# A change to a kernel

A Trainium2 kernel in Tile. Each change is traced through the code before it is run; then its result is given, and at the end why.

## The inputs

From the reference program:

~~~python
D_MODEL = 1024
BATCH = 1
SEQ = 512
DEPTH = 1
DA_HEADS = 4
DA_HEAD_DIM = 64
DA_V_DIM = 2 * DA_HEAD_DIM
DA_QK_WIDTH = DA_HEADS * 2 * DA_HEAD_DIM
DA_WIDTH = DA_HEADS * DA_V_DIM
Q_BLOCK = 128
HB_HEADS = 4
HB_HEAD_DIM = 64
HB_WIDTH = HB_HEADS * HB_HEAD_DIM
MAX_NEG_LOGIT = 80.0
GC_HEADS = 4
GC_KEY_DIM = 32
GC_VAL_DIM = 64
GC_KEY_WIDTH = GC_HEADS * GC_KEY_DIM
GC_WIDTH = GC_HEADS * GC_VAL_DIM
GC_GATE_RANK = 16
GC_GATE_NORMALIZER = 16.0
CHUNK = 64
N_BRANCH = 3
D_FF = 4 * D_MODEL
N_MOD = 6
EPS = 1e-6
IN_SIZES = (DA_QK_WIDTH, DA_QK_WIDTH, DA_WIDTH,
            HB_WIDTH, HB_WIDTH, HB_WIDTH, HB_WIDTH, HB_WIDTH,
            GC_KEY_WIDTH, GC_KEY_WIDTH, GC_WIDTH, GC_WIDTH,
            GC_GATE_RANK, GC_GATE_RANK,
            N_BRANCH * D_MODEL)
D_IN = (2 * DA_QK_WIDTH + DA_WIDTH + 5 * HB_WIDTH + 2 * GC_KEY_WIDTH + 2 * GC_WIDTH
        + 2 * GC_GATE_RANK + N_BRANCH * D_MODEL)
kernel_name = "hybrid_diffattn_hgrn2_gla_encoder"
def setup_inputs(seed: int = 0) -> dict:
    key = jax.random.key(seed)
    ks = jax.random.split(key, 21)
    nrm = lambda k, shape, scale: jax.random.normal(k, shape, jnp.float32) * scale
    gain = lambda k, shape: 1.0 + 0.05 * jax.random.normal(k, shape, jnp.float32)
    return {
        "x": nrm(ks[0], (BATCH, SEQ, D_MODEL), 1.0),
        "c": nrm(ks[1], (BATCH, D_MODEL), 1.0),
        "ada_w": nrm(ks[2], (DEPTH, D_MODEL, N_MOD * D_MODEL), 0.5 * D_MODEL ** -0.5),
        "ada_b": nrm(ks[3], (DEPTH, N_MOD * D_MODEL), 0.02),
        "norm_mix_g": gain(ks[4], (DEPTH, D_MODEL)),
        "norm_mlp_g": gain(ks[5], (DEPTH, D_MODEL)),
        "w_in": nrm(ks[6], (DEPTH, D_MODEL, D_IN), D_MODEL ** -0.5),
        "diff_lambda": nrm(ks[7], (DEPTH, 4, DA_HEAD_DIM), 0.1),
        "diff_subln_g": gain(ks[8], (DEPTH, DA_V_DIM)),
        "hgrn_lb_logits": nrm(ks[9], (DEPTH, 2, HB_WIDTH), 0.1),
        "hgrn_norm_g": gain(ks[10], (DEPTH, HB_HEAD_DIM)),
        "gla_gate_w2": nrm(ks[11], (DEPTH, 2, GC_GATE_RANK, GC_KEY_WIDTH), GC_GATE_RANK ** -0.5),
        "gla_gate_b": nrm(ks[12], (DEPTH, 2, GC_KEY_WIDTH), 0.1),
        "gla_norm_g": gain(ks[13], (DEPTH, GC_VAL_DIM)),
        "w_up_a": nrm(ks[14], (DEPTH, DA_WIDTH, D_MODEL), DA_WIDTH ** -0.5),
        "w_up_b": nrm(ks[15], (DEPTH, HB_WIDTH, D_MODEL), HB_WIDTH ** -0.5),
        "w_up_c": nrm(ks[16], (DEPTH, GC_WIDTH, D_MODEL), GC_WIDTH ** -0.5),
        "w_out": nrm(ks[17], (DEPTH, D_MODEL, D_MODEL), D_MODEL ** -0.5),
        "mlp_w1": nrm(ks[18], (DEPTH, D_MODEL, D_FF), D_MODEL ** -0.5),
        "mlp_w2": nrm(ks[19], (DEPTH, D_FF, D_MODEL), D_FF ** -0.5),
        "final_norm_g": gain(ks[20], (D_MODEL,)),
    }
def setup_inputs(seed=0):
    import zlib
    import numpy as np
    out = dict(_drawn_inputs(seed))
    spreads = {}
    factors = {'norm_mix_g': 3.859,
     'diff_lambda': 4.482,
     'diff_subln_g': 43.869,
     'hgrn_norm_g': 8.0,
     'gla_gate_w2': 3.248,
     'gla_gate_b': 8.0,
     'gla_norm_g': 8.0,
     'norm_mlp_g': 8.0}
    for name, (base, spread) in spreads.items():
        noise = np.random.default_rng([zlib.crc32(name.encode()), seed]).standard_normal(out[name].shape)
        drawn = base * np.exp(spread * noise) if base else spread * noise
        out[name] = __import__('jax').numpy.asarray(drawn.astype(out[name].dtype))
    for name, factor in factors.items():
        out[name] = (out[name] * factor).astype(out[name].dtype)
    return out
~~~

## The kernel

This version passes the check below. Parts that the changes do not touch are left out, as marked.

~~~python
from collections import deque
from contextlib import ExitStack, nullcontext
import numpy as np
import concourse.bass as bass
import concourse.tile as tile
from concourse import mybir
from concourse.masks import make_identity
from concourse._compat import with_exitstack
F32 = mybir.dt.float32
F32R = mybir.dt.float32r
U8 = mybir.dt.uint8
AF = mybir.ActivationFunctionType
# ... lines 13 to 15 left out
P = 128
S = 512
D = 1024
KT = D // P
# ... lines 20 to 25 stand in the diff
AQ, AK, AV = 0, 512, 1024
BQ, BFF, BFB, BI, BG = 1536, 1792, 2048, 2304, 2560
# ... lines 28 to 36 left out
@with_exitstack
def tile_trunk(ctx, tc, xT, cols, lam_p, w2blk, ada, slab, wtok, wlr, wck, wcq, wg, watt, wgate, wup_bc, wup_a, wout,
# ... lines 39 to 57 stand in the diff
        return pm.tile([P, S], F32, tag="mm", name=name)
    def ps_lv(name):
        return pl.tile([P, S], F32, tag="lv", name=name)
    def ps_ms(name):
        return pt.tile([P, S], F32, tag="ms", name=name)
    A.preload_act_table_set("natural_log_exp_and_others")
    warm = st("warm", mybir.dt.bfloat16)
    V.memset(warm, 0.0)
# ... lines 66 to 94 stand in the diff
    V.tensor_tensor(cs, C("c", 0, 8), ct, ALU.mult)
    x_t = []
    for k in range(KT):
        t = st(f"x{k}", pool=xp)
        nc.sync.dma_start(t, xT[k])
        x_t.append(t)
    def ada_unit(u, pool=None):
        accs = [sm.tile([P, 256], F32, tag="acc", name=f"acc{u}{i}", bufs=6) for i in range(2)]
        for i in range(2):
            w = (pool or wp).tile([P, 4, 256], F32, tag="wr", name=f"ada{u}{i}", bufs=6 if pool else 4)
            nc.sync.dma_start(w, ada[u, :, 4 * i:4 * i + 4, :])
            for k in range(4):
                kk = 4 * i + k
                acc = accs[k % 2]
                if kk < 2:
                    V.tensor_scalar(acc, w[:, k, :], cs[:, kk:kk + 1], None, ALU.mult)
                else:
                    V.scalar_tensor_tensor(acc, w[:, k, :], cs[:, kk:kk + 1], acc, ALU.mult, ALU.add)
        ps = ps_ms(f"adp{u}")
        for i in range(2):
# ... lines 115 to 120 stand in the diff
        A.activation(L[:, sl], L[:, sl], AF.Exp, scale=-0.5)
        if newton:
            t = st(name + "n", pool=pool)
            V.tensor_tensor(t[:, sl], L[:, sl], L[:, sl], ALU.mult)
            V.scalar_tensor_tensor(t[:, sl], ms[:, sl], EPS, t[:, sl], ALU.add, ALU.mult)
            V.tensor_scalar(t[:, sl], t[:, sl], -0.5, 1.5, ALU.mult, ALU.add)
            V.tensor_tensor(L[:, sl], L[:, sl], t[:, sl], ALU.mult)
        return L
    def split(src, name, pool=None, sl=slice(0, S), hi=None, lo=None, tag="t"):
        if hi is None:
            hi = pool.tile([P, S], F32R, tag=tag, name=name + "h")
            lo = pool.tile([P, S], F32R, tag=tag, name=name + "l")
        A.copy(hi[:, sl], src)
        V.tensor_tensor(lo[:, sl], src, hi[:, sl].bitcast(F32), ALU.subtract)
        return hi, lo
# ... lines 136 to 139 left out
    def pump(n):
        while queue and n > 0:
# ... lines 142 to 144 left out
            except StopIteration:
                queue.popleft()
    def need(gen):
# ... lines 148 to 154 stand in the diff
            lo = (pool or wp).tile(shape, F32R, tag="wl", name=name + "l")
            A.copy(hi, raw)
            (eng or V).tensor_tensor(lo, raw, hi.bitcast(F32), ALU.subtract)
        return hi, lo
    def mm3(ps, wh, wl, xh, xl, first, last):
        T.matmul(ps, wh, xh, start=first, stop=False)
        T.matmul(ps, wh, xl, start=False, stop=False)
        T.matmul(ps, wl, xh, start=False, stop=last)
    def square_sum(ms, src, name, first, last, eng, sls):
# ... lines 164 to 170 stand in the diff
            T.matmul(m[:, sl], onesD, lo[:, sl], start=False, stop=last)
    msx = ps_ms("msx")
    for k in range(KT):
        square_sum([msx], x_t[k], f"sq{k}", k == 0, k == KT - 1, G if k % 3 == 1 else V, [slice(0, S)])
    rx = rstd_of(msx, "rx")
    modc = const.tile([P, 48], F32, name="modc")
# ... lines 177 to 183 stand in the diff
        def first(k):
            ps = ada_unit(k, ad0)
# ... lines 186 to 189 left out
            hf = st(f"hf{k}")
# ... lines 191 to 194 left out
        ws = [first(0)]
        for k in range(KT):
            if k + 1 < KT:
                ws.append(first(k + 1))
            wh, wl = ws[k]
            for u in range(6):
                mm3(slab_ps[u], wh[:, u * P:(u + 1) * P], wl[:, u * P:(u + 1) * P], *hT[k], k == 0, k == KT - 1)
    def proj(src, name):
        wh, wl = weights(src, name, [P, KT, P])
        ps = ps_mm(name + "p")
# ... lines 205 to 208 left out
    def proj_tok(u, evac):
        parts = [weights(wtok[u, :, i * 4:(i + 1) * 4, :], f"wt{u}{i}", [P, 4, 256]) for i in range(2)]
        for t2 in range(2):
            ps = ps_mm(f"tp{u}{t2}")
            for e in range(2):
                t = t2 * 2 + e
                o = ps[:, e * 256:(e + 1) * 256]
                for k in range(KT):
                    wh, wl = (w[:, k % 4, :] for w in parts[k // 4])
                    hh, hl = (h[:, t * P:(t + 1) * P] for h in hT[k])
# ... lines 219 to 224 left out
    def sig_of(ps, name, pool=None):
        m, u = st(name + "m", pool=pool), st(name + "u", pool=pool)
        V.tensor_scalar(m, ps, 40.0, None, ALU.min)
        A.activation(u, m, AF.Exp)
        A.activation(u, u, AF.Ln, bias=one1[:, 0:1])
        G.tensor_tensor(m, m, u, ALU.subtract)
        A.activation(m, m, AF.Exp)
# ... lines 232 to 252 stand in the diff
    A.activation(lamv[:, 0:2], lamv[:, 0:2], AF.Exp)
# ... lines 254 to 274 stand in the diff
    vlp = zs.enter_context(pool_of("vlp", 2))
# ... lines 276 to 282 stand in the diff
    def hg_prep(ps, j, d, pool):
        n = f"hg{j}{d}"
        m, t, la, y, k = (st(n + s, pool=pool) for s in "mtayk")
        lbc, lc1 = lb[:, 2 * d + j:2 * d + j + 1], lb[:, 4 + 2 * d + j:4 + 2 * d + j + 1]
        V.tensor_scalar(m, ps, -80.0, None, ALU.max)
        V.tensor_scalar(t, ps, 40.0, 0.0, ALU.add, ALU.min)
        A.activation(y, m, AF.Exp, scale=-1.0)
        V.tensor_scalar(m, m, -40.0, None, ALU.max)
        V.tensor_scalar(k, y, E40, None, ALU.min)
        A.activation(la, k, AF.Ln, bias=one1[:, 0:1])
        G.tensor_tensor(m, m, la, ALU.add)
        G.tensor_tensor(la, t, la, ALU.subtract)
        A.activation(k, m, AF.Exp, scale=-1.0)
# ... lines 296 to 309 left out
        A.activation(m, m, AF.Exp, scale=-1.0)
        A.activation(la, m, AF.Ln, bias=one1[:, 0:1])
# ... lines 312 to 314 left out
    def scan_tile(n, pool, q, kf, kb, laf, lab, rows, vi, pairs, f_v, npump, done):
        st = lambda name: pool.tile([P, S], F32, tag="t", name=name)
        nh = len(rows)
        step = P // nh
        Pf, X = st(n + "P"), st(n + "X")
# ... lines 320 to 330 left out
        for li, B in enumerate(LEVELS):
# ... lines 332 to 350 left out
        ks = st(n + "ks")
# ... lines 352 to 406 left out
    def level_scores(n, B, ea, eb, rows, step, SC, mask, npump):
        for h, r0 in enumerate(rows):
            ps = ps_lv(f"{n}l{B}h{h}")
            for c in range(4):
                cc = slice(c * P, (c + 1) * P)
# ... lines 412 to 417 left out
    def head_norm(o, n, blk, g, extra, pool, dst):
        sq = st(n + "sq", pool=pool)
        A.activation(sq, o, AF.Square)
        ms = ps_ms(n + "ms")
        T.matmul(ms, blk, sq, start=True, stop=True)
# ... lines 423 to 431 left out
    cp = [ys.enter_context(pool_of(f"cp{i}", 12, "right")) for i in range(2)]
    hg = []
    for j in range(2):
# ... lines 435 to 439 left out
        hg.append((q, kf, kb, laf, lab))
    sg = [None] * 4
# ... lines 442 to 454 stand in the diff
            z = ps_mm(f"glz{d}")
            T.matmul(z, w2b[:, d, :], lr[0:32, :], start=True, stop=True)
            gl[d] = gl_prep(z, d, glp)
            yield
# ... lines 459 to 470 stand in the diff
    glp = cp[0]
    obc = [None] * 4
# ... lines 473 to 483 left out
    def gdone(pr, o):
        need(f_cg[pr])
        obc[2 + pr] = head_norm(o, f"Gn{pr}", blk64, C("g_gl"), sg[2 + pr], cp[0], op)
# ... lines 487 to 493 stand in the diff
    f_av = [later(proj_tok(2 + half, av_evac(half))) for half in range(2)]
    qk = [None] * 4
    def att_proj(hd):
# ... lines 497 to 507 stand in the diff
    scan_tile("G", glp, gl["q"], gl["k"], gl["k"], gl[0], gl[1], (0, 32, 64, 96), 1, (0, 1), f_cv, 2, gdone)
    for g in f_av + f_att:
        need(g)
    zs.close()
# ... lines 512 to 554 left out
    def merge_bc(m):
        ps = yield from proj(wgate[KT + m], f"gb{m}")
        gb = gate_of(ps, f"gbs{m}")
        ps = yield from proj(wgate[2 * KT + m], f"gc{m}")
        gc = gate_of(ps, f"gcs{m}")
        wh, wl = weights(wup_bc[m], f"ubc{m}", [P, 4, P])
        for b, g in ((0, gb), (2, gc)):
            ps = ps_mm(f"up{m}{b}")
# ... lines 563 to 576 stand in the diff
            mod_cols(ps, i, ADA_BLK[2 * u + i])
    for hd in range(4):
# ... lines 579 to 591 left out
        ps = yield from proj(wgate[m], f"ga{m}")
        gas[m] = gate_of(ps, f"gas{m}")
    for m in range(KT):
# ... lines 595 to 597 left out
        wh, wl = weights(wup_a[m], f"ua{m}", [P, 4, P])
        ps = ps_mm(f"upa{m}")
# ... lines 600 to 603 left out
        mh, ml = st(f"mgh{m}", F32R, mp), st(f"mgl{m}", F32R, mp)
        A.mul(mh, part[m], 0.5)
        V.scalar_tensor_tensor(ml, part[m], 0.5, mh.bitcast(F32), ALU.mult, ALU.subtract)
        mg.append((mh, ml))
# ... lines 608 to 732 stand in the diff
    return np.stack([w[:, s:s + n].reshape(-1, P, n).transpose(1, 0, 2) for s in starts])
def layout(x, c, ada_w, ada_b, norm_mix_g, norm_mlp_g, w_in, diff_lambda, diff_subln_g, hgrn_lb_logits, hgrn_norm_g,
           gla_gate_w2, gla_gate_b, gla_norm_g, w_up_a, w_up_b, w_up_c, w_out, mlp_w1, mlp_w2, final_norm_g):
# ... lines 736 to 752 left out
    mcols = [P * m for m in range(KT)]
    s = np.arange(P)
    blk = lambda b: (s[:, None] // b) == (s[None, :] // b)
# ... lines 756 to 761 stand in the diff
        wtok=_units(w, [BI, CV, AV, AV + 256], 256), wlr=_units(w, [CLR])[0], wck=_units(w, [CK])[0],
        wcq=_units(w, [CQ])[0], wg=_units(w, [BG, BG + P, CG, CG + P]),
# ... lines 764 to 771 stand in the diff
    from concourse.bass_utils import run_bass_kernel_spmd
    arrays = {k: np.ascontiguousarray(v) for k, v in layout(**{k: np.asarray(v) for k, v in inputs.items()}).items()}
    nc = bacc.Bacc("TRN2", target_bir_lowering=False, num_devices=1)
# ... lines 775 to 781 stand in the diff
    return np.ascontiguousarray(o.reshape(D, S).T).reshape(1, S, D)
~~~

## The check

Each version is built for the chip and then run in the instruction-level simulator with its race detector on. The run must end, and the outputs must be finite and agree with the reference within bounds. A version can fail by a data race, a semaphore race, a deadlock, NaN or inf, wrong values, a read of memory that it has not written, or a refusal by the build. The simulator fills memory that was never written with NaN and refuses most reads of bytes that still belong to an earlier tile. Tile gives a tile its slot at its first write; tiles of one tag take their slots in the order in which the code first writes them, while other ready work may be reordered; a deadlock over slots is found when the kernel is built. The race detector takes semaphore waits and drains, with what follows from them, as order. Queue order serves between TensorE's matmuls and transposes, except in the row-tile case below; on another engine it does not order a compute instruction's write after an earlier compute instruction's read, whatever the distance. It also counts as data races, when nothing orders them, two engines on one PSUM bank and 32-partition quadrant, reads included; two matmuls from different row tiles of one tiling mode into one bank and quadrant; and two Pool instructions in which different Q7 cores both read or both write the same 16 partitions, the cores being counted from each operand's start partition. A wait on an engine's compute instruction covers its earlier compute instructions. Most reads of SBUF or PSUM bytes last written under another tensor's name are refused, padding included.

## Change 1, to the kernel above

~~~diff
--- before.py
+++ after.py
@@ -20,6 +20,8 @@
 FF = 4096
 EPS = 1e-6
 LEVELS = (64, 32, 16, 8, 4, 2, 1)
+LD_W = LD_E = None
+LD_WM = LD_C = LD_N = LD_H = 200
 E40 = float(np.float32(np.exp(40.0)))
 BIG = 1e38
 LAM_INIT = 0.8 - 0.6 * 1.0
@@ -39,19 +41,21 @@
                w1, w2, negdist, lmask, bmask, outT):
     nc = tc.nc
     V, A, G, T = nc.vector, nc.scalar, nc.gpsimd, nc.tensor
+    def pool_of(name, n, side="left"):
+        return tc.tile_pool(name=name, bufs=n, side=side, reuse_waits="tile")
     const = ctx.enter_context(tc.tile_pool(name="const", bufs=1))
-    hp = ctx.enter_context(tc.tile_pool(name="hp", bufs=16))
     wp = ctx.enter_context(tc.tile_pool(name="wp", bufs=3))
-    gp = ctx.enter_context(tc.tile_pool(name="gp", bufs=7))
     xp = ctx.enter_context(tc.tile_pool(name="xp", bufs=8))
-    op = ctx.enter_context(tc.tile_pool(name="op", bufs=8))
-    vp = ctx.enter_context(tc.tile_pool(name="vp", bufs=4))
-    sm = ctx.enter_context(tc.tile_pool(name="sm", bufs=4))
+    ms_ = ExitStack()
+    c2 = ms_.enter_context(pool_of("c2", 1))
+    hp = ms_.enter_context(pool_of("hp", 16))
+    gp = ms_.enter_context(pool_of("gp", 7))
+    op = ms_.enter_context(pool_of("op", 8))
+    vp = ms_.enter_context(pool_of("vp", 4))
+    sm = ms_.enter_context(pool_of("sm", 4))
     pm = ctx.enter_context(tc.tile_pool(name="pm", bufs=3, space=PSUM))
     pl = ctx.enter_context(tc.tile_pool(name="pl", bufs=3, space=PSUM))
     pt = ctx.enter_context(tc.tile_pool(name="pt", bufs=2, space=PSUM))
-    def pool_of(name, n, side="left"):
-        return tc.tile_pool(name=name, bufs=n, side=side, reuse_waits="tile")
     def st(name, dt=F32, pool=None):
         return (pool or gp).tile([P, S], dt, tag="t", name=name)
     def ps_mm(name):
@@ -66,29 +70,29 @@
     wps = ps_mm("warm")
     for i in range(6):
         T.matmul(wps, warm[:, 0:P], warm, start=True, stop=True)
-    ident = const.tile([P, P], F32, name="ident")
+    ident = c2.tile([P, P], F32, name="ident")
     make_identity(nc, ident)
-    ones = const.tile([P, P], F32, name="ones")
+    ones = c2.tile([P, P], F32, name="ones")
     V.memset(ones, 1.0)
     onesD = const.tile([P, P], F32R, name="onesD")
     V.memset(onesD.bitcast(F32), 1.0 / D)
-    ones128 = const.tile([P, P], F32, name="ones128")
+    ones128 = c2.tile([P, P], F32, name="ones128")
     V.memset(ones128, 1.0 / P)
-    blk64 = const.tile([P, P], F32, name="blk64")
+    blk64 = c2.tile([P, P], F32, name="blk64")
     V.memset(blk64, 0.0)
     V.memset(blk64[0:64, 0:64], 1.0 / 64)
     V.memset(blk64[64:128, 64:128], 1.0 / 64)
     eps = const.tile([P, 1], F32, name="eps")
     V.memset(eps, EPS)
-    one1 = const.tile([P, 1], F32, name="one1")
+    one1 = c2.tile([P, 1], F32, name="one1")
     V.memset(one1, 1.0)
     col = const.tile([P, NCOL], F32, name="col")
     nc.sync.dma_start(col, cols)
     def C(name, i=0, n=1):
         f, w = COLS[name]
         return col[:, f + i:f + i + n]
-    cs = const.tile([P, 8], F32, name="cs")
-    ct = const.tile([P, 8], F32, name="ct")
+    cs = c2.tile([P, 8], F32, name="cs")
+    ct = c2.tile([P, 8], F32, name="ct")
     A.activation(ct, C("c", 0, 8), AF.Exp, scale=-1.0)
     V.tensor_scalar(ct, ct, BIG, 1.0, ALU.min, ALU.add)
     V.reciprocal(ct, ct)
@@ -115,6 +119,13 @@
             for j in range(2):
                 T.matmul(ps[:, 2 * i:2 * i + 2], accs[j][:, i * P:(i + 1) * P], ones[:, 0:2], start=j == 0, stop=j == 1)
         return ps
+    def rstd_into(y, t, ms):
+        A.activation(y, ms, AF.Ln, bias=eps[:, 0:1])
+        A.activation(y, y, AF.Exp, scale=-0.5)
+        V.tensor_tensor(t, y, y, ALU.mult)
+        V.scalar_tensor_tensor(t, ms, EPS, t, ALU.add, ALU.mult)
+        V.tensor_scalar(t, t, -0.5, 1.5, ALU.mult, ALU.add)
+        V.tensor_tensor(y, y, t, ALU.mult)
     def rstd_of(ms, name, sl=slice(0, S), pool=None, newton=False):
         L = st(name + "l", pool=pool)
         A.activation(L[:, sl], ms[:, sl], AF.Ln, bias=eps[:, 0:1])
@@ -148,7 +159,7 @@
         while gen in queue:
             pump(1)
     def weights(src, name, shape, eng=None, pool=None, high=True):
-        with tc.high_priority() if high else nullcontext():
+        with tc.high_priority(LD_W) if high else nullcontext():
             raw = wp.tile(shape, F32, tag="wr", name=name + "r", bufs=4)
             nc.sync.dma_start(raw, src)
             hi = (pool or wp).tile(shape, F32R, tag="wh", name=name + "h")
@@ -164,7 +175,10 @@
         hi, lo, sq = st(name + "h", F32R), st(name + "l", F32R), st(name + "s")
         al = slice(sls[0].start, sls[-1].stop)
         A.activation(hi[:, al], src[:, al], AF.Square)
-        eng.tensor_tensor(sq[:, al], src[:, al], src[:, al], ALU.mult)
+        if eng is A:
+            A.activation(sq[:, al], src[:, al], AF.Square)
+        else:
+            eng.tensor_tensor(sq[:, al], src[:, al], src[:, al], ALU.mult)
         V.tensor_tensor(lo[:, al], sq[:, al], hi[:, al].bitcast(F32), ALU.subtract)
         for m, sl in zip(ms, sls):
             T.matmul(m[:, sl], onesD, hi[:, sl], start=first, stop=False)
@@ -177,7 +191,7 @@
     def mod_cols(ps, i, blk):
         V.tensor_tensor(modc[:, blk:blk + 1], ps[:, 2 * i:2 * i + 1], C("ada_b", blk), ALU.add)
         return modc[:, blk:blk + 1]
-    amix = const.tile([P, 8], F32, name="amix")
+    amix = c2.tile([P, 8], F32, name="amix")
     hT = []
     slab_ps = [ps_mm(f"sl{u}") for u in range(3)] + [ps_lv(f"sl{u + 3}") for u in range(3)]
     with tc.tile_pool(name="ad0", bufs=6, side="right", reuse_waits="tile") as ad0:
@@ -232,21 +246,21 @@
         return m
     def gate_of(ps, name):
         u = st(name)
-        with tc.high_priority():
+        with tc.high_priority(LD_E):
             A.activation(u, ps, AF.Tanh, scale=0.5)
         return u
-    lbw = const.tile([P, 8], F32, name="lbw")
+    lbw = c2.tile([P, 8], F32, name="lbw")
     lg = C("lbl", 0, 4)
     V.tensor_tensor(lbw[:, 0:4], lg, lg, ALU.subtract)
     A.activation(lbw[:, 0:4], lbw[:, 0:4], AF.Exp)
     V.reciprocal(lbw[:, 4:8], lbw[:, 0:4])
     V.tensor_tensor(lbw[:, 0:4], lbw[:, 0:4], lbw[:, 4:8], ALU.mult)
-    lb = const.tile([P, 8], F32, name="lb")
+    lb = c2.tile([P, 8], F32, name="lb")
     V.tensor_tensor(lb[:, 0:4], lbw[:, 0:4], lbw[:, 0:4], ALU.subtract)
     V.tensor_scalar(lb[:, 4:8], lb[:, 0:4], -1.0, 1.0, ALU.mult, ALU.add)
-    lamt = const.tile([P, 256], F32, name="lamt")
+    lamt = c2.tile([P, 256], F32, name="lamt")
     nc.sync.dma_start(lamt, lam_p.partition_broadcast(P))
-    lamv = const.tile([P, 4], F32, name="lamv")
+    lamv = c2.tile([P, 4], F32, name="lamv")
     lv = lamt.rearrange("p (a b d) -> p a b d", a=2, b=2)
     V.tensor_tensor(lv[:, :, 0, :], lv[:, :, 0, :], lv[:, :, 1, :], ALU.mult)
     V.tensor_reduce(lamv[:, 0:2], lv[:, :, 0, :], AX.X, ALU.add)
@@ -254,21 +268,21 @@
     V.tensor_tensor(lamv[:, 2:3], lamv[:, 0:1], lamv[:, 1:2], ALU.subtract)
     neglam = lamv[:, 3:4]
     V.tensor_scalar(neglam, lamv[:, 2:3], LAM_INIT, -1.0, ALU.add, ALU.mult)
-    gsub = const.tile([P, 1], F32, name="gsub")
+    gsub = c2.tile([P, 1], F32, name="gsub")
     V.tensor_scalar(gsub, C("g_sub"), 1.0 - LAM_INIT, None, ALU.mult)
-    gb40 = const.tile([P, 2], F32, name="gb40")
+    gb40 = c2.tile([P, 2], F32, name="gb40")
     V.tensor_scalar(gb40, C("gate_b", 0, 2), 40.0, None, ALU.add)
-    masks = const.tile([P, 7, P], U8, name="masks")
+    masks = c2.tile([P, 7, P], U8, name="masks")
     for i in range(2):
         n = 4 - i
         t = st(f"lm{i}")
         nc.sync.dma_start(t[:, 0:n * P], lmask[:, 4 * i:4 * i + n, :])
         V.tensor_copy(masks[:, 4 * i:4 * i + n, :], t[:, 0:n * P].rearrange("p (l t) -> p l t", l=n))
-    bm = const.tile([P, 3, P], F32, name="bm")
+    bm = c2.tile([P, 3, P], F32, name="bm")
     nc.sync.dma_start(bm, bmask)
-    w2b = const.tile([32, 2, P], F32, name="w2b")
+    w2b = c2.tile([32, 2, P], F32, name="w2b")
     nc.sync.dma_start(w2b, w2blk)
-    nd = const.tile([P, 896], F32, name="nd")
+    nd = c2.tile([P, 896], F32, name="nd")
     nc.sync.dma_start(nd, negdist)
     zs = ExitStack()
     sgp = zs.enter_context(pool_of("sgp", 4))
@@ -276,7 +290,7 @@
     vals = [vlp.tile([P, 4, 256], F32, tag="v", name=f"val{i}") for i in range(2)]
     def v_evac(i):
         def f(t2, ps):
-            with tc.high_priority():
+            with tc.high_priority(LD_E):
                 A.copy(vals[i][:, t2 * 2:t2 * 2 + 2, :], ps.rearrange("p (t v) -> p t v", t=2))
         return f
     c3 = lambda t: t.rearrange("p (c t) -> p c t", c=4)
@@ -442,13 +456,13 @@
     def gsilu(i, src, n):
         ps = yield from proj(src, n)
         sg[i] = st(n + "s", pool=sgp)
-        with tc.high_priority():
+        with tc.high_priority(LD_E):
             A.copy(sg[i], ps)
     gl = {}
     def gl_gates():
         ps = yield from proj(wlr, "clr")
         lr = st("lr")
-        with tc.high_priority():
+        with tc.high_priority(LD_E):
             A.copy(lr[0:32, :], ps[0:32, :])
         yield
         for d in range(2):
@@ -459,12 +473,12 @@
     def gl_key():
         ps = yield from proj(wck, "ck")
         gl["k"] = st("ckv", pool=glp)
-        with tc.high_priority():
+        with tc.high_priority(LD_E):
             A.copy(gl["k"], ps)
     def gl_query():
         ps = yield from proj(wcq, "cq")
         gl["q"] = st("cqv", pool=glp)
-        with tc.high_priority():
+        with tc.high_priority(LD_E):
             A.mul(gl["q"], ps, 32 ** -0.5)
     f_bi = later(proj_tok(0, v_evac(0)))
     f_bg = [later(gsilu(i, wg[i], f"bg{i}")) for i in range(2)]
@@ -487,7 +501,7 @@
     av = [st(f"av{t}", pool=vp) for t in range(4)]
     def av_evac(half):
         def f(t2, ps):
-            with tc.high_priority():
+            with tc.high_priority(LD_E):
                 for e in range(2):
                     A.copy(av[t2 * 2 + e][:, half * 256:(half + 1) * 256], ps[:, e * 256:(e + 1) * 256])
         return f
@@ -497,11 +511,11 @@
         sc = 0.125 * 2.0 ** (2 * (hd + 1))
         ps = yield from proj(watt[hd], f"aq{hd}")
         qh, ql = st(f"qh{hd}", F32R, xp), st(f"ql{hd}", F32R, xp)
-        with tc.high_priority():
+        with tc.high_priority(LD_E):
             A.mul(qh, ps, sc)
             V.scalar_tensor_tensor(ql, ps, sc, qh.bitcast(F32), ALU.mult, ALU.subtract)
         ps = yield from proj(watt[4 + hd], f"ak{hd}")
-        with tc.high_priority():
+        with tc.high_priority(LD_E):
             kh, kl = split(ps, f"k{hd}", xp)
         qk[hd] = (qh, ql, kh, kl)
     f_att = [later(att_proj(0)), later(att_proj(1))]
@@ -563,14 +577,13 @@
             for k in range(2):
                 mm3(ps, wh[:, b + k, :], wl[:, b + k, :], *obc[b + k], k == 0, k == 1)
                 yield
-            with tc.high_priority():
+            with tc.high_priority(LD_E):
                 V.scalar_tensor_tensor(g, g, 1.0, ps, ALU.add, ALU.mult)
         pp = st(f"part{m}", pool=fp)
         G.tensor_tensor(pp, gb, gc, ALU.add)
         part.append(pp)
-        if m < 6:
-            ada_late(8 + 2 * m)
-            ada_late(9 + 2 * m)
+        ada_late(8 + 2 * m)
+        ada_late(9 + 2 * m)
     def ada_late(u):
         ps = ada_unit(u)
         for i in range(2):
@@ -608,125 +621,469 @@
     tc.keep_in_program_order(A.preload_act_table_set("natural_log_exp_and_others"))
     zs.close()
     ys.close()
+    ms_.close()
     gtm = lambda m: modc[:, 16 + m:17 + m]
     amlp = const.tile([P, 8], F32, name="amlp")
     V.scalar_tensor_tensor(amlp, modc[:, 32:40], 1.0, C("g_mlp", 0, 8), ALU.add, ALU.mult)
+    gp = ctx.enter_context(pool_of("gp2", 3))
+    h2p = ctx.enter_context(pool_of("h2p", 4))
+    wp2 = ctx.enter_context(pool_of("wp2", 1))
     HALF = (slice(0, 256), slice(256, 512))
     ALL = slice(0, S)
+    A11, A12, A22, S1, S2, S3, S4, A21 = range(8)
+    H = 256
     x1 = []
     for m in range(KT):
         t = st(f"x1_{m}", pool=xp)
         nc.sync.dma_start(t, xT[m])
         x1.append(t)
-    ms2 = [ps_lv(f"ms2{i}") for i in range(2)]
+    ms2 = [ps_ms(f"ms2{i}") for i in range(2)]
     def out_tile(m, sl, w):
         ps = ps_mm(f"ou{m}{sl.start}")
         for k in range(KT):
             mm3(ps[:, sl], w[0][:, k, :], w[1][:, k, :], mg[k][0][:, sl], mg[k][1][:, sl], k == 0, k == KT - 1)
         V.scalar_tensor_tensor(x1[m][:, sl], ps[:, sl], gtm(m), x1[m][:, sl], ALU.mult, ALU.add)
-    def stat(ms, m, sl):
+    def stat(ms, m, sl, eng=A):
         sls = [h for h in HALF if h.start >= sl.start and h.stop <= sl.stop]
-        square_sum([ms[HALF.index(h)] for h in sls], x1[m], f"q{ms[0].name}{m}{sl.start}", m == 0, m == KT - 1,
-                   G if m < 6 else V, sls)
-    for m in range(6):
+        square_sum([ms[HALF.index(h)] for h in sls], x1[m], f"q{ms[0].name}{m}{sl.start}", m == 0, m == KT - 1, eng, sls)
+    LATE = range(4, KT)
+    for m in range(LATE[0]):
         w = weights(wout[m], f"wo{m}", [P, KT, P])
         out_tile(m, ALL, w)
         if m > 0:
             stat(ms2, m - 1, ALL)
-    with tc.tile_pool(name="lp", bufs=2, reuse_waits="tile") as lp:
-        late = {m: weights(wout[m], f"wo{m}", [P, KT, P], pool=lp) for m in (6, 7)}
-        h2 = [tuple(hp.tile([P, S], F32R, tag="h", name=f"h2{p_}{k}") for p_ in "hl") for k in range(KT)]
-        for i, sl in enumerate(HALF):
-            out_tile(6, sl, late[6])
+    h2 = [[h2p.tile([P, 7, H], F32R, tag="f" + p_, name=f"h2{k}{p_}") for p_ in "hl"] for k in range(4)]
+    a21 = [wp2.tile([P, 4, H], F32R, tag="wt", name="a21" + p_, bufs=2) for p_ in "hl"]
+    ftp, tp, lps = ExitStack(), ExitStack(), ExitStack()
+    fta = ftp.enter_context(pool_of("fta", 4))
+    lp = [lps.enter_context(pool_of(f"lp{side}", 2, side)) for side in ("right", "left")]
+    late = {m: weights(wout[m], f"wo{m}", [P, KT, P], pool=lp[m // 6]) for m in LATE}
+    fa = [fta.tile([P, 2, H], F32, tag="f", name=f"fa{k}") for k in range(4)]
+    fb = []
+    def raw(k, f, n=1):
+        t, f = (fa[k], f) if f < 2 else (fb[k], f - 2)
+        return t[:, f:f + n, :] if n > 1 else t[:, f, :]
+    def parts(k, f, n=1):
+        if f == A21:
+            return [t[:, k, :] for t in a21]
+        return [t[:, f:f + n, :] if n > 1 else t[:, f, :] for t in h2[k]]
+    def hi_of(k, f, n=1, bias=None):
+        if bias is None:
+            A.copy(parts(k, f, n)[0], raw(k, f, n))
+        else:
+            A.activation(parts(k, f, n)[0], raw(k, f, n), AF.Identity, bias=bias)
+    def lo_of(k, f, n=1, bias=None):
+        hi, lo = parts(k, f, n)
+        if bias is None:
+            V.tensor_tensor(lo, raw(k, f, n), hi.bitcast(F32), ALU.subtract)
+        else:
+            V.scalar_tensor_tensor(lo, raw(k, f, n), bias, hi.bitcast(F32), ALU.add, ALU.subtract)
+    shf = lambda k: modc[:, 24 + k:25 + k]
+    shs = const.tile([P, 4], F32, name="shs")
+    V.tensor_tensor(shs, modc[:, 24:28], modc[:, 28:32], ALU.add)
+    def scaled(i, k, f):
+        V.scalar_tensor_tensor(raw(k % 4, f), x1[k][:, HALF[i]], amlp[:, k:k + 1], r2[i], ALU.mult, ALU.mult)
+    def small(name):
+        return gp.tile([P, H], F32, tag="c", name=name, bufs=4)
+    def rstd2(i):
+        r, t = small(f"r2{i}"), small(f"r2t{i}")
+        rstd_into(r, t, ms2[i][:, HALF[i]])
+        r2.append(r)
+    r2 = []
+    for i, sl in enumerate(HALF):
+        for m in LATE:
+            out_tile(m, sl, late[m])
+            if i == 0 and m == LATE[0]:
+                stat(ms2, m - 1, ALL)
+            elif m > LATE[0]:
+                stat(ms2, m - 1, sl)
+        if i == 0:
+            with tc.high_priority(LD_N):
+                stat(ms2, KT - 1, sl)
+                rstd2(i)
+                for k in range(4):
+                    for k2, f in ((k, A11), (k + 4, A12)):
+                        scaled(0, k2, f)
+                        hi_of(k, f, bias=shf(k2))
+                        lo_of(k, f, bias=shf(k2))
+    ring = [0]
+    def split_tiles(shape, name):
+        ring[0] += 1
+        p_ = wx if ring[0] % 4 == 0 else wp
+        return [p_.tile(shape, F32R, tag="w" + e, name=name + e) for e in "hl"]
+    def load(src, shape, name):
+        t = wp.tile(shape, F32, tag="wr", name=name, bufs=4)
+        nc.sync.dma_start(t, src)
+        return t
+    h1 = {}
+    def h1_tile(f):
+        p_ = h1b if f % 16 > 7 else h1a
+        h1[f] = [p_.tile([P, S], F32R, tag="h" + e, name=f"h1{f}{e}") for e in "hl"]
+    class Plain:
+        def __init__(self, u):
+            self.u, self.raw, self.w, self.ps, self.r = u, {}, {}, {}, {}
+        def load(self, j):
+            self.raw[j] = load(w1[self.u, :, 2 * j:2 * j + 2, :], [P, 2, 512], f"w1{self.u}r{j}")
+        def hi(self, j):
+            self.w[j] = split_tiles([P, 2, 512], f"w1{self.u}{j}")
+            A.copy(self.w[j][0], self.raw[j])
+        def lo(self, j):
+            V.tensor_tensor(self.w[j][1], self.raw[j], self.w[j][0].bitcast(F32), ALU.subtract)
+        def prod(self, i, j):
+            if j not in self.ps:
+                self.ps[j] = (ps_lv if j else ps_mm)(f"w1{self.u}p{j}")
+            wh, wl = self.w[j]
+            o = self.ps[j][:, HALF[i]]
+            for k in range(2):
+                for s in range(4):
+                    cc = slice(s * P, (s + 1) * P)
+                    xh, xl = parts(s, (A11, A12)[k] if i == 0 else (A21, A22)[k])
+                    T.matmul(o, wh[:, k, cc], xh, start=k == 0 and s == 0, stop=False, skip_group_check=True)
+                    T.matmul(o, wh[:, k, cc], xl, start=False, stop=False, skip_group_check=True)
+                    T.matmul(o, wl[:, k, cc], xh, start=False, stop=k == 1 and s == 3, skip_group_check=True)
+        def act(self, j):
+            f = 2 * self.u + j
+            h1_tile(f)
+            r = self.r[j] = st(f"r{f}")
+            A.activation(r, self.ps[j], AF.Relu)
+            A.activation(r, r, AF.Square)
+            A.copy(h1[f][0], r)
+        def out(self, j):
+            f = 2 * self.u + j
+            V.tensor_tensor(h1[f][1], self.r[j], h1[f][0].bitcast(F32), ALU.subtract)
+    class Unit:
+        def __init__(self, u):
+            self.u, self.name = u, f"w1{u}"
+            self.raw, self.t, self.w, self.ps, self.cp = {}, {}, {}, {}, {}
+        def load(self, j):
+            self.raw[j] = load(w1[self.u, :, 2 * j:2 * j + 2, :], [P, 2, 512], f"{self.name}r{j}")
+        def b(self, key):
+            return self.raw[int(key[2]) - 1][:, int(key[1]) - 1, :] if key[0] == "B" else self.t[key]
+        def sum(self, key):
+            if key in ("T1", "T3"):
+                t = wp2.tile([P, 2, 512], F32, tag="wt", name=self.name + key, bufs=2)
+                self.t.update({key: t[:, 0, :], {"T1": "T2", "T3": "T4"}[key]: t[:, 1, :]})
+            a, b_ = {"T1": ("B12", "B11"), "T2": ("B22", "T1"), "T3": ("B22", "B12"), "T4": ("B21", "T2")}[key]
+            V.tensor_tensor(self.t[key], self.b(a), self.b(b_), ALU.subtract)
+        def hi(self, key):
+            pair = next(k for k in (("B11", "B21"), ("T1", "T2"), ("T3", "T4"), ("B22",)) if key in k)
+            if key not in self.w:
+                if len(pair) == 2:
+                    ts = split_tiles([P, 2, 512], self.name + key)
+                else:
+                    ts = [vp2.tile([P, 1, 512], F32R, tag="v" + e, name=self.name + key + e) for e in "hl"]
+                self.w.update({k: [t[:, i, :] for t in ts] for i, k in enumerate(pair)})
+            A.copy(self.w[key][0], self.b(key))
+        def lo(self, key):
+            V.tensor_tensor(self.w[key][1], self.b(key), self.w[key][0].bitcast(F32), ALU.subtract)
+        def prod(self, i):
+            key, f, bank = {1: ("B11", A11, "X"), 2: ("B21", A12, "Y"), 3: ("B22", S4, "Z"), 4: ("T4", A22, "X"),
+                            5: ("T1", S1, "Z"), 6: ("T2", S2, "X"), 7: ("T3", S3, "X")}[i]
+            if bank not in self.ps:
+                self.ps[bank] = (ps_mm if bank == "X" else ps_lv)(self.name + bank)
+            ps = self.ps[bank][:, 0:H]
+            wh, wl = self.w[key]
+            for s in range(4):
+                cc = slice(s * P, (s + 1) * P)
+                xh, xl = parts(s, f)
+                T.matmul(ps, wh[:, cc], xh, start=i in (1, 2, 5) and s == 0, stop=False, skip_group_check=True)
+                T.matmul(ps, wh[:, cc], xl, start=False, stop=False, skip_group_check=True)
+                T.matmul(ps, wl[:, cc], xh, start=False, stop=s == 3, skip_group_check=True)
+        def copy(self, key, bank):
+            t = self.cp[key] = small(self.name + key)
+            A.copy(t, self.ps[bank][:, 0:H])
+        def add(self, i, j, bank, key):
+            V.tensor_tensor(self.r[j][:, HALF[i]], self.ps[bank][:, 0:H], self.cp[key], ALU.add)
+        def c11(self):
+            self.r = [st(f"r{2 * self.u + j}") for j in range(2)]
+            self.add(0, 0, "Y", "p1")
+        c22 = lambda self: self.add(1, 1, "X", "p5")
+        c12 = lambda self: self.add(0, 1, "Z", "u2")
+        def c21(self):
+            A.copy(self.r[0][:, HALF[1]], self.ps["X"][:, 0:H])
+        def relu(self, j):
+            V.scalar_tensor_tensor(self.r[j], self.r[j], 0.0, self.r[j], ALU.max, ALU.mult)
+        def act(self, j):
+            f = 2 * self.u + j
+            h1_tile(f)
+            A.copy(h1[f][0], self.r[j])
+        def out(self, j):
+            f = 2 * self.u + j
+            V.tensor_tensor(h1[f][1], self.r[j], h1[f][0].bitcast(F32), ALU.subtract)
+    class Down:
+        def __init__(self, g, m):
+            self.g, self.m, self.name, self.ps = g, m, f"w2{g}{m}", None
+        def load(self):
+            self.raw = load(w2[self.g, self.m], [P, KT, P], self.name + "r")
+        def hi(self):
+            self.w = split_tiles([P, KT, P], self.name)
+            A.copy(self.w[0], self.raw)
+        def lo(self):
+            V.tensor_tensor(self.w[1], self.raw, self.w[0].bitcast(F32), ALU.subtract)
+        def prod(self, ks=range(KT), sl=ALL):
+            if self.ps is None:
+                self.ps = ps_mm(self.name)
+            wh, wl = self.w
+            for k in ks:
+                xh, xl = h1[8 * self.g + k]
+                mm3(self.ps[:, sl], wh[:, k, :], wl[:, k, :], xh[:, sl], xl[:, sl], k == 0, k == KT - 1)
+        def out(self, sl=ALL):
+            x = x1[self.m][:, sl]
+            V.scalar_tensor_tensor(x, self.ps[:, sl], modc[:, 40 + self.m:41 + self.m], x, ALU.mult, ALU.add)
+    def pair_stat(m, sl):
+        hi, lo, sq = (h1a.tile([P, S], d, tag="h" + e, name=f"q{m}{sl.start}{e}")
+                      for e, d in (("h", F32R), ("l", F32R), ("h", F32)))
+        A.activation(hi[:, sl], x1[m][:, sl], AF.Square)
+        A.activation(sq[:, sl], x1[m][:, sl], AF.Square)
+        V.tensor_tensor(lo[:, sl], sq[:, sl], hi[:, sl].bitcast(F32), ALU.subtract)
+        return hi, lo
+    def pair_sum(m, sl, hl):
+        for ms, h in zip(ms3, HALF):
+            if h.start >= sl.start and h.stop <= sl.stop:
+                for i, t in enumerate(hl):
+                    T.matmul(ms[:, h], onesD, t[:, h], start=m == 0 and i == 0, stop=m == KT - 1 and i == 1)
+    plain = [Plain(u) for u in range(4)]
+    unit = {u: Unit(u) for u in range(4, 16)}
+    down = [[Down(g, m) for m in range(KT)] for g in range(4)]
+    with tc.high_priority(LD_WM):
+        for u in plain[:2]:
+            for j in range(2):
+                u.load(j)
+        for i in range(3):
+            plain[i // 2].hi(i % 2)
+            plain[i // 2].lo(i % 2)
+    ET = mybir.EngineType
+    sl = HALF[1]
+    with tc.manual_schedule(engines={ET.PE, ET.DVE, ET.Activation, ET.Pool}):
+        p0, p1, p2, p3 = plain
+        p0.prod(0, 0)
+        stat(ms2, KT - 1, sl)
+        p0.prod(0, 1)
+        rstd2(1)
+        lps.close()
+        h1a = ctx.enter_context(pool_of("h1a", 8, "right"))
+        wx = ctx.enter_context(pool_of("wx", 1, "right"))
+        ftb = ftp.enter_context(pool_of("ftb", 4))
+        fb = [ftb.tile([P, 6, H], F32, tag="f", name=f"fb{k}") for k in range(4)]
+        p1.hi(1)
+        p2.load(0)
+        p2.load(1)
+        def half1(k, f):
+            scaled(1, k + 4 * (f == A22), f)
+            hi_of(k, f, bias=shf(k + 4 * (f == A22)))
+            if late_lo:
+                lo_of(*late_lo.popleft())
+            late_lo.append((k, f, 1, shf(k + 4 * (f == A22))))
+        late_lo = deque()
+        for k in range(4):
+            half1(k, A21)
+        p1.prod(0, 0)
+        p1.lo(1)
+        for k in range(4):
+            half1(k, A22)
+        lo_of(*late_lo.popleft())
+        p1.prod(0, 1)
+        p3.load(0)
+        def form_s(k):
+            V.tensor_tensor(raw(k, S1), raw(k, A21), raw(k, A22), ALU.add)
+            V.tensor_tensor(raw(k, S2), raw(k, S1), raw(k, A11), ALU.subtract)
+            hi_of(k, S1, bias=shs[:, k:k + 1])
+            V.tensor_tensor(raw(k, S3), raw(k, A11), raw(k, A21), ALU.subtract)
+            hi_of(k, S2, bias=shf(k + 4))
+            V.tensor_tensor(raw(k, S4), raw(k, A12), raw(k, S2), ALU.subtract)
+            hi_of(k, S3, 2)
+            lo_of(k, S1, bias=shs[:, k:k + 1])
+            lo_of(k, S2, bias=shf(k + 4))
+            lo_of(k, S3, 2)
+        p0.prod(1, 0)
+        form_s(0)
+        p0.prod(1, 1)
+        p0.act(0)
+        p2.hi(0)
+        p0.out(0)
+        p2.lo(0)
+        p1.prod(1, 0)
+        p0.act(1)
+        p2.hi(1)
+        p0.out(1)
+        p2.lo(1)
+        form_s(1)
+        p1.prod(1, 1)
+        p1.act(0)
+        p1.out(0)
+        p3.load(1)
+        p2.prod(0, 0)
+        p2.prod(1, 0)
+        p1.act(1)
+        p3.hi(0)
+        p1.out(1)
+        p3.lo(0)
+        form_s(2)
+        p2.prod(0, 1)
+        p2.prod(1, 1)
+        p2.act(0)
+        p2.out(0)
+        p3.hi(1)
+        p3.lo(1)
+        form_s(3)
+        ftp.close()
+        h1b = ctx.enter_context(pool_of("h1b", 8))
+        vp2 = ctx.enter_context(pool_of("vp2", 1))
+        p3.prod(0, 0)
+        p3.prod(1, 0)
+        p2.act(1)
+        p2.out(1)
+        for m in range(2):
+            down[0][m].load()
+            down[0][m].hi()
+            down[0][m].lo()
+        p3.prod(0, 1)
+        p3.prod(1, 1)
+        p3.act(0)
+        p3.out(0)
+        unit[4].load(0)
+        unit[4].load(1)
+        unit[4].hi("B11")
+        unit[4].hi("B21")
+        unit[4].lo("B11")
+        unit[4].lo("B21")
+        unit[4].sum("T1")
+        unit[4].sum("T2")
+        def frame(L, U, a, b, N, na, nb):
+            turn = isinstance(L, Plain) or L.u % 4 == 3
+            ks = range(6) if turn else range(KT)
+            a.prod(ks)
+            if isinstance(L, Plain):
+                L.act(1)
+                L.out(1)
+            else:
+                L.c21()
+                L.relu(0)
+                L.act(0)
+                L.out(0)
+            U.hi("T1")
+            U.hi("T2")
+            U.lo("T1")
+            U.lo("T2")
+            U.hi("B22")
+            na.load()
+            nb.load()
+            b.prod(ks)
+            if turn:
+                a.prod(range(6, KT))
+                b.prod(range(6, KT))
+            U.sum("T3")
+            U.sum("T4")
+            U.lo("B22")
+            a.out()
+            U.hi("T3")
+            U.hi("T4")
+            U.lo("T3")
+            U.lo("T4")
+            if N:
+                N.load(0)
+                N.load(1)
+            U.prod(1)
+            b.out()
+            na.hi()
+            na.lo()
+            U.prod(5)
+            U.copy("p1", "X")
+            U.prod(6)
+            U.copy("p5", "Z")
+            U.prod(2)
+            U.copy("u2", "X")
+            nb.hi()
+            nb.lo()
+            if N:
+                N.hi("B11")
+                N.hi("B21")
+                N.lo("B11")
+                N.lo("B21")
+                N.sum("T1")
+                N.sum("T2")
+            U.prod(7)
+            U.c11()
+            U.prod(3)
+            U.c22()
+            U.prod(4)
+            U.c12()
+            U.relu(1)
+            U.act(1)
+            U.out(1)
+        L = p3
+        for u in range(4, 16):
+            g, i = divmod(u, 4)
+            a, b = down[g - 1][2 * i:2 * i + 2]
+            na, nb = down[g - (i < 3)][(2 * i + 2) % 8:(2 * i + 2) % 8 + 2]
+            frame(L, unit[u], a, b, unit.get(u + 1), na, nb)
+            L = unit[u]
+        ms3 = [ps_ms(f"ms3{i}") for i in range(2)]
+        dn = down[3]
+        sq = {}
+        def prep(m):
+            dn[m].hi()
+            dn[m].lo()
+        def norm(i):
+            r, t = small(f"r3{i}"), small(f"r3t{i}")
+            rstd_into(r, t, ms3[i][:, HALF[i]])
+            return r
+        def scale(i, r, m):
+            if m % 2 == 0:
+                sq["o"] = wp.tile([P, 2, H], F32, tag="wr", name=f"o{m}{i}", bufs=4)
+            V.scalar_tensor_tensor(sq["o"][:, m % 2, :], x1[m][:, HALF[i]], C("g_fin", m), r, ALU.mult, ALU.mult)
+            if m % 2:
+                nc.sync.dma_start(outT[m - 1:m + 1, :, HALF[i]].rearrange("m p t -> p m t"), sq["o"])
+        for i in range(2):
+            dn[i].prod(range(6))
+        L.c21()
+        L.relu(0)
+        L.act(0)
+        L.out(0)
+        for m in range(2, KT):
+            dn[m].load()
+        prep(2)
+        for i in range(2):
+            dn[i].prod(range(6, KT))
+            dn[i].out()
             if i == 0:
-                stat(ms2, 5, ALL)
-            out_tile(7, sl, late[7])
-            with tc.high_priority():
-                for m in (6, 7):
-                    stat(ms2, m, sl)
-                r2 = rstd_of(ms2[i], f"r2{i}", sl, newton=True)
-                for k in range(KT):
-                    hf = st(f"h2f{k}{i}")
-                    (G if k % 3 == 2 else V).tensor_tensor(hf[:, sl], x1[k][:, sl], r2[:, sl], ALU.mult)
-                    A.activation(hf[:, sl], hf[:, sl], AF.Identity, bias=modc[:, 24 + k:25 + k], scale=amlp[:, k:k + 1])
-                    split(hf[:, sl], "", sl=sl, hi=h2[k][0], lo=h2[k][1])
-    h1a = ctx.enter_context(pool_of("h1a", 8))
-    h1p = ctx.enter_context(pool_of("h1p", 24, "right"))
-    NE = 3
-    h1 = {}
-    def relu2(ps, f):
-        r = st(f"r{f}")
-        A.activation(r, ps, AF.Relu)
-        V.tensor_tensor(r, r, r, ALU.mult)
-        h1[f] = split(r, f"h1{f}", h1a if f % 16 < 4 else h1p)
-    def early():
-        ws = [weights(w1[f], f"w1{f}", [P, KT, P]) for f in range(NE)]
-        pss = [ps_mm(f"m1{f}") for f in range(NE)]
-        for sl in HALF:
-            for k in range(KT):
-                for f in range(NE):
-                    mm3(pss[f][:, sl], ws[f][0][:, k, :], ws[f][1][:, k, :], h2[k][0][:, sl], h2[k][1][:, sl],
-                        k == 0, k == KT - 1)
-        for f in range(NE):
-            relu2(pss[f], f)
-    def mlp1(f):
-        wh, wl = weights(w1[f], f"w1{f}", [P, KT, P])
-        ps = ps_mm(f"m1{f}")
-        for k in range(KT):
-            mm3(ps, wh[:, k, :], wl[:, k, :], *h2[k], k == 0, k == KT - 1)
-        relu2(ps, f)
-    gtf = lambda m: modc[:, 40 + m:41 + m]
-    ms3 = [ps_lv(f"ms3{i}") for i in range(2)]
-    def mlp2(g, m, sl, ws):
-        ps = ps_mm(f"m2{g}{m}{sl.start}")
-        for k in range(16):
-            wh, wl = ws[k]
-            hh, hl = h1[16 * g + k]
-            mm3(ps[:, sl], wh, wl, hh[:, sl], hl[:, sl], k == 0, k == 15)
-        V.scalar_tensor_tensor(x1[m][:, sl], ps[:, sl], gtf(m), x1[m][:, sl], ALU.mult, ALU.add)
-    def w2u(g, m):
-        ws = [weights(w2[g, m, i], f"w2{g}{m}{i}", [P, 8, P]) for i in range(2)]
-        return [(ws[k // 8][0][:, k % 8, :], ws[k // 8][1][:, k % 8, :]) for k in range(16)]
-    def w2_late(m):
-        ws = []
-        with tc.high_priority():
-            for i in range(2):
-                raw = wp.tile([P, 8, P], F32, tag="wr", name=f"w2l{m}{i}r", bufs=4)
-                nc.sync.dma_start(raw, w2[1, m, i])
-                for j in range(2):
-                    hi, lo = split(raw[:, 4 * j:4 * j + 4, :].rearrange("p k n -> p (k n)"), f"w2l{m}{i}{j}", hp, tag="h")
-                    ws += [(hi[:, k * P:(k + 1) * P], lo[:, k * P:(k + 1) * P]) for k in range(4)]
-        return ws
-    early()
-    for f in range(NE, 16):
-        mlp1(f)
-        if f in (6, 8, 10, 12):
-            ada_late(20 + (f - 6) // 2)
-    for m in range(8):
-        mlp2(0, m, ALL, w2u(0, m))
-    for f in range(16, 32):
-        mlp1(f)
-    for m in range(6):
-        mlp2(1, m, ALL, w2u(1, m))
-        if m > 0:
-            stat(ms3, m - 1, ALL)
-    late = {m: w2_late(m) for m in (6, 7)}
-    for i, sl in enumerate(HALF):
-        mlp2(1, 6, sl, late[6])
-        if i == 0:
-            stat(ms3, 5, ALL)
-        mlp2(1, 7, sl, late[7])
-        with tc.high_priority():
-            for m in (6, 7):
-                stat(ms3, m, sl)
-            r3 = rstd_of(ms3[i], f"r3{i}", sl, newton=True)
-            for m in range(KT):
-                if m % 2 == 0:
-                    o = st(f"o{m}{i}").rearrange("p (m t) -> p m t", m=2)
-                (G if m % 3 == 2 else V).tensor_tensor(o[:, m % 2], x1[m][:, sl], r3[:, sl], ALU.mult)
-                A.mul(o[:, m % 2], o[:, m % 2], C("g_fin", m))
-                if m % 2:
-                    nc.sync.dma_start(outT[m - 1:m + 1, :, sl].rearrange("m p t -> p m t"), o)
+                prep(3)
+        for m in range(2, 6):
+            dn[m].prod()
+            prep(m + 2)
+            sq[m - 2] = pair_stat(m - 2, ALL)
+            if m > 2:
+                pair_sum(m - 3, ALL, sq[m - 3])
+            dn[m].out()
+        h0, h1_ = HALF
+        dn[6].prod(sl=h0)
+        pair_sum(3, ALL, sq[3])
+        sq[4] = pair_stat(4, ALL)
+        sq[5] = pair_stat(5, ALL)
+        dn[6].out(h0)
+        sq[6] = pair_stat(6, h0)
+        dn[7].prod(sl=h0)
+        pair_sum(4, ALL, sq[4])
+        pair_sum(5, ALL, sq[5])
+        dn[7].out(h0)
+        sq[7] = pair_stat(7, h0)
+        dn[6].prod(sl=h1_)
+        pair_sum(6, h0, sq[6])
+        pair_sum(7, h0, sq[7])
+        r = norm(0)
+        dn[6].out(h1_)
+        sq[6] = pair_stat(6, h1_)
+        dn[7].prod(sl=h1_)
+        pair_sum(6, h1_, sq[6])
+        for m in range(KT):
+            scale(0, r, m)
+            if m == 3:
+                dn[7].out(h1_)
+                sq[7] = pair_stat(7, h1_)
+                pair_sum(7, h1_, sq[7])
+        r = norm(1)
+        for m in range(KT):
+            scale(1, r, m)
 ADA_BLK = [b for j in range(8) for b in (8 + j, j)] + list(range(16, 24)) + \
     [b for j in range(8) for b in (32 + j, 24 + j)] + list(range(40, 48))
 def _units(w, starts, n=P):
@@ -756,6 +1113,8 @@
     lmask = np.stack([blk(2 * b) & ~blk(b) for b in LEVELS[1:]] + [blk(1)], 1).astype(f32)
     bmask = np.stack([(s[:, None] // 64) == (s[None, :] // 64)] +
                      [(s[:, None] // 32) == (2 * p + s[None, :] // 64) for p in range(2)], 1).astype(f32)
+    w1 = mlp_w1[0].reshape(2, 4, P, 16, 2, P).transpose(3, 2, 4, 0, 1, 5).reshape(16, P, 4, 512)
+    w2 = mlp_w2[0].reshape(4, KT, P, KT, P).transpose(0, 3, 2, 1, 4)
     negdist = -np.abs(s[:, None] - np.arange(896)[None, :] + 384).astype(f32)
     return dict(
         xT=x[0].T.reshape(KT, P, S), cols=cols, lam_p=diff_lambda[0].reshape(256), w2blk=w2blk, ada=ada, slab=slab,
@@ -764,8 +1123,7 @@
         watt=_units(w, [AQ + P * i for i in range(4)] + [AK + P * i for i in range(4)]),
         wgate=_units(w, [GT + P * i for i in range(24)]),
         wup_bc=_units(up_b, mcols), wup_a=_units(w_up_a[0], mcols), wout=_units(w_out[0], mcols),
-        w1=_units(mlp_w1[0], [P * f for f in range(32)]),
-        w2=mlp_w2[0].reshape(2, 2, 8, P, 8, P).transpose(0, 4, 1, 3, 2, 5),
+        w1=w1, w2=w2,
         negdist=negdist, lmask=lmask, bmask=bmask)
 def kernel(**inputs):
     import concourse.bacc as bacc
@@ -775,7 +1133,7 @@
     aps = {k: nc.dram_tensor(k, a.shape, mybir.dt.from_np(a.dtype), kind="ExternalInput").ap()
            for k, a in arrays.items()}
     aps["outT"] = nc.dram_tensor("outT", (KT, P, S), F32, kind="ExternalOutput").ap()
-    with tile.TileContext(nc) as tc:
+    with tile.TileContext(nc, schedule_with_timeline_sim=True) as tc:
         tile_trunk(tc, **aps)
     r = run_bass_kernel_spmd(nc, [arrays], core_ids=[0])
     o = np.asarray(r.results[0]["outT"])
~~~

### Trace

1. Hunks in order.
- `LD_*` constants: priorities only.
- Pools `c2, hp, gp, op, vp, sm` move onto `ms_`, with `reuse_waits="tile"`.
- Most constants move to `c2`; `onesD, eps, col, modc` stay in `const`.
- `rstd_into` is new. `square_sum` may square on ScalarE.
- `merge_bc` calls `ada_late` for all m.
- MLP rewritten: `ms_.close()`; pools `gp2, h2p, wp2, fta, ftb, lp, h1a, h1b, wx, vp2`; classes `Plain`, `Unit` (Strassen-Winograd), `Down`; PSUM tags `mm, lv, ms`; `manual_schedule`.
- Host layouts of `w1`, `w2`; scheduler flag.

2. Is `modc` complete? Units run 8+2m and 9+2m up to 23, so `ADA_BLK[2*u+i]` reaches index 47. All calls sit in `merge_bc`, printed above `ms_.close()`. After the close the code reads `eps, onesD, col, modc, amlp, shs`, all in `const`. The pool `mp` behind `mg` is left out; the two `lp` pools and `zs.close(); ys.close()` give no printed conflict.

3. Layout. `reshape(2,4,P,16,2,P)` is (kh, s, p, u, j, n). The transpose gives (u, p, j, kh, s, n), so axis 2 is 2j+kh and `cc` selects s. `b("B"+a+b)` reads `raw[b-1][:, a-1]`, that is j=b-1, kh=a-1. Correct as B[kh][j]. `Plain.prod` pairs kh=0 with A11/A21 and kh=1 with A12/A22. `w2` becomes (g, m, p, k, n), matching `h1[8*g+k]`.

4. Algebra. S1=A21+A22, S2=S1-A11, S3=A11-A21, S4=A12-S2. T1=B12-B11, T2=B22-T1, T3=B22-B12, and T4=B21-T2, the negated form.
- X: P1 (start); copy p1; +P6 gives U2, copy u2; +P7 gives U3.
- `c22` = U3+p5. Then `prod(4)` adds A22·(B21-T2), so `c21` = U3-P4. Correct.
- Z: P5 (start), copy p5, +P3; `c12` = P5+P3+U2. Y: `c11` = P2+p1.
- Biases: S1 carries shf(k)+shf(k+4)=`shs`; S2 carries shf(k+4); S3 none; S4 shf(k+4)-shf(k+4)=0. All match `form_s`.

5. Raw indices. `raw` puts f=0,1 in `fa` and f=2..7 in `fb[k]` rows 0..5. `raw(k,S3,2)` is rows 3:5, and `parts(k,S3,2)` is `h2` rows 5:7 of 7. `fb` is rebound before the first use of f≥2. `scaled(1,k+4,A22)` writes `raw(k%4)`, in range.

6. PSUM bits. The Trainium skill, PSUM page, states that `first_mm` clears the bits over the whole bank but not the data. `Plain` finishes half 0 of a bank before `start` on half 1, and `act` reads afterwards: data intact. X, Y, Z each have one start and no second group in their bank. In `Down`, `dn[6].prod(sl=h0)` ends before the h1 group starts. `ms2[i]` and `ms3[i]` are separate tiles. Each VectorE op has at most one PSUM tensor input. Reads between accumulations (`copy` on ScalarE, `add` on VectorE) are tile accesses that Tile orders by bank.

7. PSUM slots. `mm` (3): p0.0, p1.0, p2.0 live; p3.0 takes the slot of p0.0, freed by `p0.act(0)`. In a frame: a takes a slot while L.X is live, b the third, and U.X needs L.X, freed by `L.c21()`, written earlier. Next a needs the old a, freed at `a.out()`. `lv`: Z then Y per unit, both read within the frame. `ms3` follows `ms2`, read by `rstd2(1)`. No cycle.

8. Split ring: `wp` 3 slots, `wx` 1, every fourth call on `wx`.
- r1 p0.0, r2 p0.1, r3 p1.0 go to `wp`; r4 p1.1 goes to `wx`, which exists by `p1.hi(1)`.
- r5 `p2.hi(0)` follows `p0.prod(1,1)`; r6 needs p0.1, done; r7 `p3.hi(0)` follows `p1.prod(1,0)`; r8 follows `p1.prod(1,1)`.
- r9, r10 (down) follow `p2.prod`; r11 (B11) follows `p3.prod(1,0)`.
- Frame 4: r12 T1 on `wx` (p3.1 done). r13 T3 needs a, finished. r14 `na.hi` needs b, finished. r15 `nb.hi` needs B11/B21, after `U.prod(2)`. r16 N needs T1/T2, after `prod(6)`. Each call reuses the tile four calls back, five calls per frame, same pattern.
- End: `prep(2)` reuses U15's T1 pair; `prep(3)` reuses T3; `prep(4)` reuses dn0; `prep(m+2)` at m=3 reuses dn1; at m=4 dn2; at m=5 dn3. All consumed earlier.

9. Tag `wr`, 4 slots, with SP in order. In a frame: U.raw0, U.raw1, na, nb are live. `N.load(0)` needs a free slot: U.raw0 is last read by `sum("T1")`, `lo("B21")` and `sum("T4")`, and U.raw1 by `lo("B22")`, all written before `N.load`. Next `na.load` takes old na, freed at `na.lo`. At the end six loads are written in a row. dn6 waits for `prep(2)`, which of these six loads depends only on dn2's. SP is outside the manual engine set. The `o` tiles come after `prep(7)`.

10. Small tags. `wt` (2 slots): `a21` pair until `p3.prod(1,1)`; unit 4's T1 tile follows it. In frame 4, T3 takes the second slot; N's T1 needs U's T1/T2 tile, last read by `sum("T4")`. Tag `c` (4): p1, p5, u2 per frame, all read within it; r2[1] is done after `half1`. `gp2` tag `t` (3): `stat` needs exactly three. `c11` needs two while L's r are released by `L.out(0)` and `L.out(1)`.

11. `h1` slots. `h1a`: f%16≤7, 8 per tag. Group 0 fills it; group 1 goes to `h1b` during u=4..7, while `down[0]` reads group 0. Does f=16 wait on group 0? It is first written by `U.act(1)` (f=17) at the end of frame 8; `down[0][6:8]` finish in frame 7. Turn frames: at u=4, L=p3 and f=7 is written after `a.prod(range(6))`; at u=8, f=14 likewise precedes k=6. For u=12, f=25 needs `h1b`, freed by `down[1][6:8]` in frame 11. f=16 is written in frame 9. `na, nb` at u=7 are `down[1][0:2]`, at u=15 `down[3][0:2]`. Correct. `down[2][6:8]` finish in frame 15, so `pair_stat` finds `h1a` free. `hh` sequence: hi0, sq0, ... hi2, sq2, hi3, sq3 fill 8; `pair_sum(0)` precedes hi4. `sq` tiles free at once.

12. `stat` order: stat(3, ALL) at i=0, m=4, then stats 4..7 per half. Each reads only `al`. `ms3` sums 0..3 in order, 4, 5, then halves; stop at m=7. `scale(0, ·)` reads half 0 only, all written.

13. Space at the MLP peak, per partition in KiB: `wp` 16+12+12=40, `xp` 16, `gp2` 6+4=10, `h2p` 2×4×7=56, `wp2` 8, `h1a` 32, `wx` 8, `h1b` 32, `vp2` 4: 206. In bytes 210,944. `const`: `onesD` 512, `modc` 192, `eps, amlp, shs` about 96 padded, `col` of unprinted `NCOL`. About 211,750 plus `col`, against roughly 212,992 usable (the Trainium skill, SBUF page: about 208 KiB). Around 1,200 bytes remain for `col`, some 300 columns. The transition phase swaps `h1b`+`vp2` (36) for `fta` 8 + `ftb` 24 (32), smaller. The late-weights phase holds `lp` 32, `fta` 8 and `mg` 32 in place of 76: 202. `mp` must be released before `h1a`; its lines are left out.

14. Operands. The only new PSUM readers are VectorE and ScalarE. F32R tiles are written by engines, not cast by DMA. `relu` computes max(r,0)·r = relu². Strassen sums in fp32 with three-term splits add only small rounding error.

15. Weighing. No certain fault follows from the printed lines. The main risk is SBUF space, with about 1 KiB to spare and `col` and `mp` unseen. The riskiest new access is X accumulating across ScalarE and VectorE reads, closed by the single `start=i in (1, 2, 5) and s == 0` and Tile's bank ordering. A slot deadlock under `manual_schedule` was not found. The forecast is a pass.

Verdict before the run: it passes the check (chance of passing: 62 in 100).

### Result

The version passed the check.

## Why change 1 passed

A near version deadlocked:

~~~text
DeadlockException: Deadlock detected!
Tile w204h_6306 (needed by I-6308, InstTensorCopy from kernel.py::820) is waiting for a slot of tag 'wh' of pool 'wp' (bufs=3); all of that tag's slots are held by w15B11h_6149, w15T1h_6239, w15T3h_6282.
Tile w206r_6453 (needed by I-6454, InstDMACopy from kernel.py::716) is waiting for a slot of tag 'wr' of pool 'wp' (bufs=4); all of that tag's slots are held by w16r0_6288, w16r1_6290, w204r_6248, w205r_6250.
If the tiles on a line above must be live at the same time, raise bufs= for their tag or give some of them another tag.
  line 1136, in kernel: with tile.TileContext(nc, schedule_with_timeline_sim=True) as tc:
~~~

From that version to this one:

~~~diff
--- before.py
+++ after.py
@@ -994,4 +994,6 @@
             U.prod(2)
             U.copy("u2", "X")
+            nb.hi()
+            nb.lo()
             if N:
                 N.hi("B11")
@@ -1003,6 +1005,4 @@
             U.prod(7)
             U.c11()
-            nb.hi()
-            nb.lo()
             U.prod(3)
             U.c22()
~~~

The tightest place is the ring in `split_tiles`: `wx if ring[0] % 4 == 0 else wp`. With three `wh` slots in `wp` and one in `wx`, a call needs one of the tiles holding its pool's slots to be released, and the oldest of them is the tile made four calls earlier. The deciding rule comes from the code and the message: at least one of the tiles holding its pool's slots must have a last reader that does not wait on the new tile's writer.

In this version a frame calls T1, T3, na, nb, N.B11 (calls 12 to 16 in frame 4). nb reuses U's B11/B21 pair, last read by `U.prod(2)`; N.B11 reuses the T1/T2 pair, last read by `U.prod(6)`. Both are written earlier.

The near version wrote `nb.hi()` after `N.hi("B11")`, which shifts the order. Frame 4 gives 15 N.B11, 16 nb. Frame 5 gives 17 `w15T1h`, 18 `w15T3h`, then 19 `w204h`, which needs a `wp` slot. Its holders are calls 15, 17 and 18, exactly the message's `w15B11h`, `w15T1h`, `w15T3h`.

`na.hi()` is written after `U.prod(1)` and `b.out()`. `w15B11h` also holds B21 until `U.prod(2)`, which comes after `U.prod(6)` on TensorE. `U.prod(6)` accumulates into X and must wait for `U.copy("p1", "X")`, which stands behind the stuck `na.hi()` on ScalarE. The other two holders cannot free a slot either: `w15T1h` is last read by `U.prod(6)` and `w15T3h` by `U.prod(4)`. That closes the cycle. The `wr` line likely follows from it, since `w204r` is freed only by `na.lo()`. No program was built, so nothing reached a chip.

The trace in hindsight. Step 8 decided it: it tied `nb.hi` to the B11/B21 pair and `U.prod(2)`, the order the near version broke.

Step 11 has its frames right but slips in one sentence. `U.act(1)` does write f=17 at the end of frame 8 and `down[0][6:8]` do finish in frame 7, but the step gives that write as the first write of f=16; f=16 is written by `L.act(0)` in frame 9, as the step later states.

Step 13 rested on left-out lines (`NCOL`, `mp`); its 206 KiB, 210,944 bytes, recounts correctly. The simulator pass settles that space sufficed and that no slot cycle exists in this build. Behaviour on a chip: not run.

To carry over. When calls that draw tiles from a fixed ring are placed in a manually scheduled loop, number the calls over at least two trips. For each, name the tile it replaces and confirm that tile's last reader depends neither on the new write nor on work queued behind it on the same engine.
